# A change to a kernel

A Trainium2 kernel in raw Bass. Each change is traced through the code before it is run; then its result is given, and at the end why.

## The inputs

From the reference program:

~~~python
D_MODEL = 1024
BATCH = 1
SEQ = 512
DEPTH = 1
HEAD_DIM = 64
ROPE_THETA = 10000.0
NORM_EPS = 1e-6
NEG_INF = -1e30
DIFF_HEADS = 4
DIFF_V_DIM = 2 * HEAD_DIM
DIFF_WIDTH = DIFF_HEADS * DIFF_V_DIM
Q_BLOCK = 128
NSA_HEADS = 8
NSA_KV_GROUPS = 2
NSA_HEADS_PER_GROUP = NSA_HEADS // NSA_KV_GROUPS
NSA_WIDTH = NSA_HEADS * HEAD_DIM
KV_COLS = NSA_KV_GROUPS * HEAD_DIM
CMP_BLOCK = 32
CMP_STRIDE = 16
CMP_HIDDEN = 4 * HEAD_DIM
SLC_BLOCK = 64
SLC_TOPK = 16
WINDOW = 512
NSA_Q_BLOCK = 64
N_BRANCHES = 3
MIX_WIDTH = DIFF_WIDTH + NSA_WIDTH
IN_COLS = 2 * DIFF_HEADS * 2 * HEAD_DIM + DIFF_WIDTH + NSA_WIDTH + 6 * KV_COLS + NSA_HEADS * N_BRANCHES
D_FF = ((8 * D_MODEL + 3 * 256 - 1) // (3 * 256)) * 256
DEPTH_2 = 2
N_EVEN = (DEPTH_2 + 1) // 2
N_ODD = DEPTH_2 // 2
D_CONV_A = D_MODEL // 2
N_FOX_HEADS = (D_MODEL // 2) // HEAD_DIM
D_FOX = N_FOX_HEADS * HEAD_DIM
SHORT_CONV_WIDTH = 3
CONFORMER_CONV_WIDTH = 31
BLOCK_Q = 128
_FF_RAW = -(-8 * D_MODEL // 3)
OFF_GB = 0
def setup_inputs(seed=0):
    out = dict(first_inputs(seed))
    for name, value in second_inputs(seed + 1).items():
        if name != "x":
            out[name + "_2"] = value
    return out
def setup_inputs(seed=0):
    import zlib
    import numpy as np
    out = dict(_drawn_inputs(seed))
    spreads = {}
    factors = {'lambda_q2': 8.0,
     'k_cmp_pos': 8.0,
     'b_pw1_2': 5.798,
     'b_dw_2': 3.237,
     'ln_b_2': 6.635,
     'b_pw2_2': 3.814}
    for name, (base, spread) in spreads.items():
        noise = np.random.default_rng([zlib.crc32(name.encode()), seed]).standard_normal(out[name].shape)
        drawn = base * np.exp(spread * noise) if base else spread * noise
        out[name] = jnp.asarray(drawn.astype(out[name].dtype))
    for name, factor in factors.items():
        out[name] = (out[name] * factor).astype(out[name].dtype)
    return out
~~~

## The kernel

This version passes the check below. Parts that the changes do not touch are left out, as marked.

~~~python
import math
from contextlib import ExitStack, contextmanager
import numpy as np
import concourse.bass as bass
from concourse import mybir
P = 128
S = 512
D = 1024
KC = D // P
NB = S // P
HD = 64
F = 2816
FC = F // P
CMP_STRIDE, CMP_LEN = 16, 32
NCMP = (S - CMP_LEN) // CMP_STRIDE + 1
TAPS = 31
NEG = -1e30
EPS_RMS, EPS_LN = 1e-6, 1e-5
LAM_INIT = 0.8 - 0.6 * math.exp(-0.3 * 0)
UNIT, DOWN_UNIT = 8, FC // 2
# ... lines 21 to 26 left out
A_BANKS = [("kc", 0), ("vc", 1), ("vg_0", 2), ("vg_1", 3), ("vg_2", 5), ("vg_3", 4), ("nq0", 1), ("nq1", 0), ("nq2", 2), ("hidden", 4),
           ("nq3", 3), ("ks", 5), ("kw", 1), ("dq0", 0), ("dq1", 2), ("dq2", 3), ("dq3", 5), ("dk0", 1), ("turned", 0), ("w2", 2),
           ("dk1", 3), ("dk2", 5), ("dk3", 1), ("dv_0", 2), ("dv_1", 3), ("dv_2", 4), ("dv_3", 5)]
A_BANK = dict(A_BANKS)
ROPES = ["kc", "nq0", "nq1", "nq2", "nq3", "ks", "kw", "dq0", "dq1", "dq2", "dq3", "dk0", "dk1", "dk2", "dk3"]
TOKEN_MAJOR = [f"{v}_{b}" for v in ("vg", "dv") for b in range(4)]
VG = 2 * P + 24
# ... lines 34 to 49 stand in the diff
    return name[0] == "v"
F32, F32R, BF16 = mybir.dt.float32, mybir.dt.float32r, mybir.dt.bfloat16
ALU = mybir.AluOpType
ACT = mybir.ActivationFunctionType
# ... lines 54 to 59 left out
COL, NCOL = {}, 0
for _name, _n in _COLS:
    COL[_name] = NCOL
    NCOL += _n
_TABS = [("ident", P), ("causal", P), ("cmp_mask", NB * 32), ("cmp_keep", 32)]
TAB, NTAB = {}, 0
# ... lines 66 to 68 left out
class Count:
    def __init__(self):
        self.base, self.reg, self.per = {}, None, {}
    def now(self, name, more=0):
        value = self.base.get(name, 0) + more
        return self.reg * self.per[name] + value if self.reg is not None and name in self.per else value
    def take(self, name, n=1):
        self.base[name] = self.base.get(name, 0) + n
        return self.now(name)
    @contextmanager
    def loop(self, engine, times, **per):
        start = dict(self.base)
        with engine.Fori(0, times) as i:
            self.reg, self.per = i, per
            yield i
        for name, value in self.base.items():
            assert value - start.get(name, 0) == per.get(name, 0), name
            self.base[name] = start.get(name, 0) + times * (value - start.get(name, 0))
        self.reg, self.per = None, {}
DIFF_STEPS = [("diff", h, 0, i) for h in range(4) for i in reversed(range(NB))]
NSA_STEPS = [("nsa", n, b, i) for n in range(4) for b in (1, 2) for i in reversed(range(NB))]
STEPS = DIFF_STEPS + NSA_STEPS
# ... lines 91 to 104 left out
OPEN = 4
SUMS = KC - 2
TURNED_BY_ACT = (1, 2, 3)
def two_blocks(nc, xt, cols_in, tabs_in, angles_in, w8, w11, out):
    ctx = ExitStack()
    with ctx:
        def sb(name, shape, dt=F32, where=None):
            return (where or ctx).enter_context(nc.sbuf_tensor(name, shape, dt))
        def sem(name):
            return ctx.enter_context(nc.semaphore(name))
        x = sb("x", [P, KC, S])
        cols = sb("cols", [P, NCOL])
        tabs = sb("tabs", [P, NTAB])
        ones = sb("ones", [P, P])
# ... lines 119 to 121 left out
        squares = sb("squares", [P, 2, S])
        total = sb("total", [P, S])
        scale_row = sb("scale_row", [P, S])
        variance = sb("variance", [P, NB])
        root = sb("root", [P, NB])
        scale_col = sb("scale_col", [P, NB])
        tmp = sb("tmp", [P, 2, S])
# ... lines 129 to 138 left out
        region = ExitStack()
# ... lines 140 to 143 left out
        region = ExitStack()
# ... lines 145 to 147 left out
        region = ExitStack()
        m_mix = sb("m_mix", [P, KC, S], F32, region)
        region.close()
        region = ExitStack()
# ... lines 152 to 175 left out
        region = ExitStack()
# ... lines 177 to 188 left out
        region.close()
        region = ExitStack()
        forget = sb("forget", [8, 5, S], F32, region)
        region.close()
# ... lines 193 to 204 stand in the diff
        ident = tabs[:, TAB["ident"]:TAB["ident"] + P]
        weights_landed = [sem(f"weights_landed_{j}") for j in range(RAW)]
        x_landed = [sem(f"x_landed_{j}") for j in range(4)]
        cols_landed, tabs_landed, decay_landed, stored = (
# ... lines 209 to 216 stand in the diff
            sem(s) for s in ("pair_scored", "pair_transposed", "pair_mixed"))
        pair_maxed, coef_ready, pair_copied_dve, head_done = (
            sem(s) for s in ("pair_maxed", "coef_ready", "pair_copied_dve", "head_done"))
        later_set = sem("later_set")
# ... lines 221 to 227 stand in the diff
        rope_parted_cos = sem("rope_parted_cos")
        set_up, rope_parted, rope_added, angles_scaled, partner_read = (
# ... lines 230 to 242 stand in the diff
        rope_shifted, tok_high, v_out, hid_silu, hid_high, cmp_exped, cmp_turned = (
            sem(s) for s in ("rope_shifted", "tok_high", "v_out", "hid_silu", "hid_high", "cmp_exped", "cmp_turned"))
        exped, turned_act, diff_squared, diff_rooted = (
            sem(s) for s in ("exped", "turned_act", "diff_squared", "diff_rooted"))
        silu_ready, hidden_high, forget_act, sigmoid_ready, ln_silu = (
            sem(s) for s in ("silu_ready", "hidden_high", "forget_act", "sigmoid_ready", "ln_silu"))
        def col(name, j=0, n=1):
            return cols[:, bass.ds(j + COL[name], n)]
# ... lines 251 to 254 left out
        def block_tokens(kind, j, halves):
            a, first = divmod(j, 8)
# ... lines 257 to 275 left out
        def _(sp):
            sp.dma_start(cols[:], cols_in).then_inc(cols_landed, 16)
            n = Count()
            at = {UNIT: 0, DOWN_UNIT: 0}
# ... lines 280 to 285 left out
            for tiles, count in SEGMENTS:
                source = w8 if tiles == UNIT else w11
# ... lines 288 to 297 left out
                first = at[tiles] + peel
# ... lines 299 to 309 left out
        def _(pool):
            n = Count()
            def split(tiles, j):
                slot, w = j % SLOTS, tiles * P
                pool.wait_ge(weights_landed[j % RAW], n.take(f"landed_{j % RAW}", 16))
                if n.base.get("units", 0) >= SLOTS:
                    pool.wait_ge(unit_done, n.now("units", 1 - SLOTS))
# ... lines 317 to 320 left out
                nc.gpsimd.tensor_tensor(w_lo[:, slot, 0:w], raw[:, j % RAW, 0:w], w_hi[:, slot, 0:w].bitcast(F32),
                                        ALU.subtract).then_inc(units_split, 1)
            def add_norm():
                n.take("post_scaled")
# ... lines 325 to 330 stand in the diff
                    if combined_by_dve(t):
                        continue
                    pool.wait_ge(coef_ready, t + 1)
                    if kind == "diff":
# ... lines 335 to 337 left out
                        nc.gpsimd.tensor_tensor(e_ring[:, 0, t % 4, 0:w], e_ring[:, 0, t % 4, 0:w], e_ring[:, 1, t % 4, 0:w],
                                                ALU.add).then_inc(weighed, 1)
                    else:
                        nc.gpsimd.tensor_tensor(e_ring[:, :, t % 4, 0:w], e_ring[:, :, t % 4, 0:w],
                                                coef[:, c:c + 2].unsqueeze(2).to_broadcast([P, 2, w]), ALU.mult).then_inc(weighed, 1)
            ends, u = [], 0
            for tiles, count in SEGMENTS:
# ... lines 345 to 350 stand in the diff
                    ends.append((tiles, u + count, None))
                u += count
            for tiles, end, action in ends:
                count = end - n.base.get("units", 0)
                peel = SLOTS if n.base.get("units", 0) == 0 else 0
                for j in range(peel):
                    split(tiles, j)
                times, rest = divmod(count - peel, SLOTS)
# ... lines 359 to 370 left out
        def _(pe):
            n = Count()
            def three(out_ap, lhs, rhs, first, last):
                pe.matmul(out_ap, lhs[0], rhs[0], start=first, stop=False)
                pe.matmul(out_ap, lhs[0], rhs[1], start=False, stop=False)
                return pe.matmul(out_ap, lhs[1], rhs[0], start=False, stop=last)
# ... lines 377 to 380 left out
            def next_bank():
                g = n.base.get("group", 0)
                if g >= 4:
                    pe.wait_ge(evacuated, n.now("group", -3))
                n.take("group")
                return g % 4
            def feature_unit(h, tiles=UNIT, first=True, last=True, bank=None, width=S, k_wait=None):
                w = next_unit()
                for t in range(tiles):
                    if k_wait is not None:
                        pe.wait_ge(h_low, k_wait + t + 1)
                    mm = three(psum[:, bank, 0:width], [w[0](t), w[1](t)], h(t), first and t == 0,
                               last and t == tiles - 1)
                mm.then_inc(unit_done, 1)
# ... lines 395 to 400 left out
            def col_stat():
                pe.wait_ge(summed, n.take("summed", SUMS))
                add_columns(total, True, False)
                pe.wait_ge(squared, n.take("squared", KC))
                add_columns(squares[:, (KC - 1) % 2, :], False, True)
            def post_stat():
                stay_warm(1, STAT_ROW)
                col_stat()
                stay_warm(1, STAT_ROW, blocks=2)
                row_stat()
                stay_warm(4, STAT_COL)
            def add_columns(source, first, last):
                for b in range(NB):
# ... lines 414 to 426 stand in the diff
                    mm = pe.matmul(psum[:, STAT_ROW, b * P:(b + 1) * P], scale_col[:, b:b + 1].to_broadcast([P, P]),
                                   ident, start=True, stop=True)
                mm.then_inc(row_spread, 1)
            def opening(stat, order=tuple(range(KC))):
                banks, units = [], []
                for u in range(OPEN):
                    banks.append(next_bank())
                    units.append(next_unit())
# ... lines 435 to 439 left out
                for t in range(KC - 2):
                    pe.wait_ge(h_low, start + t + 1)
# ... lines 442 to 451 left out
            def turn(behind=1):
# ... lines 453 to 456 left out
                for b in range(NB):
                    mm = pe.transpose(psum[:, 4 + r % 2, b * P:(b + 1) * P], tmp[:, r % 2, b * P:(b + 1) * P], ident)
                mm.then_inc(partnered, 1)
                n.take("partners")
            def project(order):
                opening(True)
                turned = 0
                for j in range(len(order)):
                    if j >= OPEN:
                        feature_unit(h_of, bank=next_bank())
                    upto = 1 if j < OPEN else min(j, turned + 2)
                    while j >= OPEN - 1 and turned < upto:
                        if turned_chunk(order[turned]):
                            turn(max(j, OPEN - 1) - turned)
                        turned += 1
                for t in range(turned, len(order) - 1):
                    if turned_chunk(order[t]):
                        turn(len(order) - 1 - t)
# ... lines 475 to 652 left out
            def turn_hidden():
                pe.wait_ge(hid_read, 1)
                bank = free_bank("turned")
                for m in range(2):
                    for kind in range(2):
                        place = slice(m * P + kind * HD, m * P + (kind + 1) * HD)
                        mm = pe.matmul(psum[:, bank, place], hid_rows[:, kind, m * P:(m + 1) * P], both_halves[:], start=True, stop=True)
                mm.then_inc(hid_turned, 1)
            def second_layer():
# ... lines 662 to 666 left out
                for g in range(2):
                    part = slice((2 + g) * CMP, (2 + g) * CMP + NCMP)
                    for m in range(2):
                        mm = three(psum[0:NCMP, bank, HD + g * HD:2 * HD + g * HD], [hid_hi[:, m, part], hid_lo[:, m, part]],
                                   [w[0](2 + m)[:, 0:HD], w[1](2 + m)[:, 0:HD]], m == 0, m == 1)
                mm.then_inc(unit_done, 1)
            def cmp_scores(i):
# ... lines 674 to 676 left out
                for head in range(8):
                    g = head // 4
                    mm = pe.matmul(psum[:, 6 + g, CMP * (head % 4):CMP * (head % 4) + NCMP],
# ... lines 680 to 682 left out
            def cmp_turn(i):
# ... lines 684 to 686 left out
                for g in range(2):
                    mm = pe.transpose(psum[:, 6 if i == NB - 1 else 0, g * P:(g + 1) * P], e_ring[:, 0, i, g * P:(g + 1) * P], ident)
# ... lines 689 to 736 left out
            project(B_ORDER)
            pe.wait_ge(decay_landed, 16 * 8)
            fox_attention(fox_rows(), e_ring_b, t_ring_b, {1: 2, 2: 2, 3: 2, 4: 2, 5: 1})
            pe.wait_ge(row_done, len(fox_rows()))
# ... lines 741 to 773 stand in the diff
        @block.scalar
        def _(act):
            n = Count()
            def copy(out_ap, in_ap, **kw):
                return nc.scalar.activation(out_ap, in_ap, ACT.Copy, **kw)
            def square(j, source):
                if j >= 3:
                    act.wait_ge(summed, n.base.get("summed", 0) + j - 2)
                place = total[:] if j == 0 else squares[:, 1, :] if j == KC - 1 else psum[:, 4 + j % 2, :]
# ... lines 783 to 795 stand in the diff
                        act.wait_ge(x_ready, n.take("x_ready"))
                        copy(h_hi[:, c, :], x[:, c, :], scale=col(pre, c)).then_inc(h_high, 1)
                    if c:
                        square(c - 1, x[:, c - 1, :])
                roots()
            def outputs(m, k, bias=None):
                load_sqrt()
                for c in range(KC - 1):
                    act.wait_ge(evacuated, n.take("evacuated"))
                    square(c, m[:, c, :])
                act.wait_ge(unit_done, NORMS_AT[k])
                act.wait_ge(summed, n.base.get("summed", 0) + KC - 3)
# ... lines 808 to 825 left out
            def pair_attention(extra):
                for t in range(len(STEPS) + PAIR_MIX + 2):
# ... lines 828 to 834 left out
                    if t < len(STEPS):
                        c, w = step_col(t), (STEPS[t][3] + 1) * P
                        for m in range(2):
                            act.wait_ge(pair_maxed, 2 * t + m + 1)
                            nc.scalar.activation(e_ring[:, m, t % 4, 0:w], e_ring[:, m, t % 4, 0:w], ACT.Exp, scale=-1.0,
                                                 bias=neg_max[:, c + m:c + m + 1], accum_out=row_sum[:, c + m:c + m + 1])\
# ... lines 841 to 847 left out
            def fox_attention(rows, e, t_out, maxima, sums):
                for t in range(len(rows) + LAG_TURN + 1):
                    if t < len(rows):
# ... lines 851 to 854 left out
                        nc.scalar.activation(e[:, 0, t % 4, 0:(i + 1) * P], psum[:, t % 4, 0:(i + 1) * P], ACT.Exp,
                                             bias=maxima[:, t:t + 1], accum_out=sums[:, t:t + 1]).then_inc(exped, 1)
# ... lines 857 to 898 left out
            for b in range(NB):
                bank, scale = A_BANK[f"vg_{b}"], scale_col[:, b:b + 1]
# ... lines 901 to 954 left out
            for c in range(4):
                act.wait_ge(mix_step, 5 * (c + 1))
                if c == 0:
                    act.wait_ge(unit_done, NORMS_AT[1] + len(B_ORDER))
                copy(h_hi[:, c, :], y_conv[:, c, :]).then_inc(h_high, 1)
            fox_attention(fox_rows(), e_ring_b, t_ring_b, neg_max_b, row_sum_b)
            turn_outputs(4, 4)
            outputs(m_mix, 2)
            norm("ffn_pre_0")
            swiglu(m_ffn, 3)
# ... lines 965 to 1002 stand in the diff
            act.wait_ge(x_ready, 1)
        @block.vector
        def _(dve):
            n = Count()
            v = nc.vector
            def add_square(c):
                if c == 0:
                    return
                dve.wait_ge(squared, n.take("squared", 2 if c == 1 else 1))
                if c >= 2:
                    dve.wait_ge(summed, n.now("summed"))
                v.tensor_tensor(total[:], total[:], psum[:, 4 + c % 2, :], ALU.add).then_inc(summed, 1)
                n.take("summed")
            def root_and_spread():
                dve.wait_ge(rooted, n.take("rooted"))
                v.reciprocal(scale_col[:], root[:]).then_inc(col_ready, 1)
                dve.wait_ge(row_spread, n.take("row_spread"))
            def stat(columns=2):
                dve.wait_ge(column_added, n.take("column_added", columns))
                v.tensor_scalar(variance[:], psum[:, STAT_COL, 0:NB], 1.0 / D, EPS_RMS, ALU.mult, ALU.add).then_inc(col_scaled, 1)
                root_and_spread()
# ... lines 1024 to 1035 stand in the diff
                                       ALU.mult, ALU.subtract).then_inc(h_low, 1)
                n.take("h_low")
            def norm(m, post, pre):
                for c in range(KC + 2):
                    if c < KC:
                        if c >= 2:
                            dve.wait_ge(x_ready, n.base.get("x_ready", 0) + c - 1)
                        v.scalar_tensor_tensor(tmp[:, c % 2, :], m[:, c, :], col(post, c), psum[:, STAT_ROW, :],
                                               ALU.mult, ALU.mult).then_inc(post_scaled, 1)
                        n.take("post_scaled")
                        if c == 0:
                            dve.wait_ge(post_scaled, n.now("post_scaled"))
                            v.tensor_tensor(x[:, 0, :], x[:, 0, :], tmp[:, 0, :], ALU.add).then_inc(x_ready, 1)
# ... lines 1049 to 1057 left out
            def group(u=1):
                bank = n.base.get("evacuated", 0) % 4
                dve.wait_ge(unit_done, n.take("unit_done", u))
                n.take("evacuated")
                return psum[:, bank, :]
            def outputs(m, units, bias=None):
                for c in range(KC):
                    source = group(units)
# ... lines 1066 to 1343 left out
            for j, name in enumerate(B_ORDER):
# ... lines 1345 to 1388 left out
                elif which in ("q", "k"):
# ... lines 1390 to 1392 left out
                    place = q_fox if which == "q" else k_fox
                    scale = HD ** -0.5 if which == "q" else 1.0
# ... lines 1395 to 1398 left out
                    ins.then_inc(evacuated, 1)
                if j and turned_chunk(B_ORDER[j - 1]):
                    partner(B_ORDER[j - 1], j - 1)
            for c in range(4):
                dve.wait_ge(h_high, n.take("h_high"))
                v.tensor_tensor(h_lo[:, c, :], y_conv[:, c, :], h_hi[:, c, :].bitcast(F32), ALU.subtract).then_inc(h_low, 1)
                n.take("h_low")
            fox_attention(fox_rows(), e_ring_b, t_ring_b, neg_max_b, row_sum_b, inv_sum_b)
            turn_outputs(4, 4)
            outputs(m_mix, 1)
# ... lines 1409 to 1464 stand in the diff
                        .then_inc(h_low, 1)
                    n.take("h_low")
            outputs(m_mix, 1, "b_pw2")
            norm(m_mix, "mix_post_1", "ffn_pre_1")
            swiglu(m_ffn)
            norm(m_ffn, "ffn_post_1", None)
def shape_tables():
    inv = (1.0 / (np.float32(10000.0) ** (np.arange(0, HD, 2, dtype=np.float32) / np.float32(HD)))).astype(np.float32)
# ... lines 1473 to 1476 left out
    t[:, TAB["ident"]:TAB["ident"] + P] = np.eye(P)
    t[:, TAB["causal"]:TAB["causal"] + P] = np.where(np.arange(P)[None, :] <= np.arange(P)[:, None], 0.0, NEG)
    token = np.arange(S).reshape(NB, P).T
    end = np.arange(32) * CMP_STRIDE + CMP_LEN - 1
    seen = (end[None, None, :] <= token[:, :, None]) & (np.arange(32) < NCMP)
    t[:, TAB["cmp_mask"]:TAB["cmp_mask"] + NB * 32] = np.where(seen, 0.0, NEG).reshape(P, NB * 32)
    t[:, TAB["cmp_keep"]:TAB["cmp_keep"] + 32] = seen[:, 0, :]
# ... lines 1484 to 1489 stand in the diff
    return out
def lay_out(a):
    a = {k: np.asarray(v) for k, v in a.items()}
    w_in = a["w_in"][0]
    nq = 12 * P
    order = np.concatenate([np.arange(nq)] + [np.arange(nq + HD * (c + 4 * g), nq + HD * (c + 4 * g) + HD)
                                              for c in range(4) for g in range(2)] + [np.arange(nq + 8 * HD, w_in.shape[1])])
    w_in = pad_columns(w_in[:, order], 23 * P)
    all8 = slice(0, 8)
    w2 = np.zeros((P, 8, P), np.float32)
    k2, v2 = a["k_cmp_w2"][0].reshape(2, P, HD), a["v_cmp_w2"][0].reshape(2, P, HD)
# ... lines 1501 to 1504 left out
    wide = []
# ... lines 1506 to 1524 left out
    def swiglu(gate, up, w_down):
        for f in range(FC):
            wide.extend([tiles_of(gate, all8, f), tiles_of(up, all8, f)])
        for c in range(KC):
            down.extend([tiles_of(w_down, slice(DOWN_UNIT * h, DOWN_UNIT * (h + 1)), c) for h in range(2)])
    rows = np.concatenate([np.arange(4 * P)] + [np.arange(4 * P + HD * head, 4 * P + HD * head + HD) for c in range(4) for head in (c, c + 4)])
    wide += [tiles_of(a["w_out"][0][rows], all8, c) for c in range(KC)]
    swiglu(a["w_gate"][0], a["w_up"][0], a["w_down"][0])
    w = pad_columns(a["w_in_2"][0], 25 * P)
# ... lines 1534 to 1541 stand in the diff
    def put(name, vector):
        vector = vector.reshape(-1, P).T
        cols[:, COL[name]:COL[name] + vector.shape[1]] = vector
    for name, source in (("attn_pre", a["attn_pre_norm"][0]), ("attn_post", a["attn_post_norm"][0]),
                         ("ffn_pre", a["ffn_pre_norm"][0]), ("ffn_post", a["ffn_post_norm"][0]),
                         ("b_pw1", a["b_pw1_2"][0]), ("b_dw", a["b_dw_2"][0]), ("ln_g", a["ln_g_2"][0]),
# ... lines 1548 to 1557 left out
    for name, source in (("k_pos", a["k_cmp_pos"][0]), ("v_pos", a["v_cmp_pos"][0])):
# ... lines 1559 to 1580 left out
~~~

## The check

Each version is built for the chip and then run in the instruction-level simulator with its race detector on. The run must end, and the outputs must be finite and agree with the reference within bounds. A version can fail by a data race, a semaphore race, a deadlock, NaN or inf, wrong values, a read of memory that it has not written, or a refusal by the build. The simulator fills memory that was never written with NaN and refuses most reads of bytes that still belong to an earlier tile.

## Change 1, to the kernel above

~~~diff
--- before.py
+++ after.py
@@ -34,16 +34,23 @@
 CMP = 32
 B_ORDER = ["f"] + [f"{w}{c}" for c in range(4) for w in ("gc", "xa", "gb")] + [f"{w}{c}" for w in "vqk" for c in range(4)]
 B_CHUNK = {**{f"{w}{c}": 4 * j + c for j, w in enumerate(("gb", "gc", "xa", "q", "k", "v")) for c in range(4)}, "f": 24}
+CONV_DVE, CONV_PE = (0, 1, 2, 3), (4, 5, 6, 7)
+CONFORMER = ["g0", "v0", "g1", "v1", "g2", "v2", "g3", "v3", "g4", "v4", "g5", "v5", "c4a", "c4b",
+             "g6", "v6", "c5a", "c5b", "g7", "v7", "c6a", "c6b", "c7a", "c7b"]
+CENTRED_WHOLE = (2, 3)
+LN_ORDER = (0, 4, 1, 5, 2, 6, 3, 7)
+LN_BY_POOL = 6
+SUM_AFTER = {1: 19, 2: 20, 3: 23, 4: 24, 5: 28}
+SHIFT, REACH = 8, 15
+OP = S + TAPS - 1 - SHIFT
+TAP_BANK, HIGH_BANK, PIVOT_BANK, SIGMOID_BANK = 4, 5, 6, 7
 SEGMENTS = [(UNIT, A_UNITS + KC + 2 * FC), (DOWN_UNIT, 2 * KC),
             (UNIT, len(B_ORDER) + KC + 2 * FC), (DOWN_UNIT, 2 * KC),
-            (UNIT, 2 * KC + KC + 2 * FC), (DOWN_UNIT, 2 * KC)]
+            (UNIT, len(CONFORMER) + KC + 2 * FC), (DOWN_UNIT, 2 * KC)]
 _A, _B = A_UNITS + KC, len(B_ORDER) + KC
 _FFN = 2 * FC + 2 * KC
-NORMS_AT = [_A, _A + _FFN, _A + _FFN + _B, _A + 2 * _FFN + _B, _A + 2 * _FFN + _B + 3 * KC, _A + 3 * _FFN + _B + 3 * KC]
-CONV_PE = (5, 6, 7)
-CONV_ORDER = [0, 1, 2, 5, 3, 6, 4, 7]
-CONV_PACE = 10
-DIAGONALS = 40
+NORMS_AT = [_A, _A + _FFN, _A + _FFN + _B, _A + 2 * _FFN + _B, _A + 2 * _FFN + _B + len(CONFORMER) + KC, _A + 3 * _FFN + _B + len(CONFORMER) + KC]
+CONFORMER_AT = NORMS_AT[3]
 def a_done(name):
     return A_STREAM.index(name) + 1
 def turned_chunk(name):
@@ -193,12 +200,12 @@
         region = ExitStack()
         glu = sb("glu", [P, KC, S + TAPS - 1], F32, region)
         y_dw = sb("y_dw", [P, KC, S], F32, region)
-        diag_hi = sb("diag_hi", [P, DIAGONALS, P], F32R, region)
-        diag_lo = sb("diag_lo", [P, DIAGONALS, P], F32R, region)
-        glu_hi = sb("glu_hi", [P, len(CONV_PE), S + TAPS - 1], F32R, region)
-        glu_lo = sb("glu_lo", [P, len(CONV_PE), S + TAPS - 1], F32R, region)
-        taps_hi = sb("taps_hi", [P, len(CONV_PE) * TAPS], F32R, region)
-        taps_lo = sb("taps_lo", [P, len(CONV_PE) * TAPS], F32, region)
+        op_hi = sb("op_hi", [P, len(CONV_PE), 2, OP], F32R, region)
+        op_lo = sb("op_lo", [P, len(CONV_PE), 2, OP], F32R, region)
+        glu_lo = sb("glu_lo", [P, 2, S], F32R, region)
+        square_sum = sb("square_sum", [P, S], F32, region)
+        ln_mean = sb("ln_mean", [P, NB], F32, region)
+        ln_less = sb("ln_less", [P, NB], F32, region)
         region.close()
         psum = ctx.enter_context(nc.psum_tensor("psum", [P, 8, 512], F32))
         STAT_ROW, STAT_COL = 6, 7
@@ -209,8 +216,8 @@
             sem(s) for s in ("cols_landed", "tabs_landed", "decay_landed", "stored"))
         unit_taken, high_split, units_split = sem("unit_taken"), sem("high_split"), sem("units_split")
         x_ready = sem("x_ready")
-        unit_done, column_added, row_added, row_turned, row_spread, partnered, conv_done, tap_used = (
-            sem(s) for s in ("unit_done", "column_added", "row_added", "row_turned", "row_spread", "partnered", "conv_done", "tap_used"))
+        unit_done, column_added, row_spread, partnered, pivot_added, ln_columns, mean_spread = (
+            sem(s) for s in ("unit_done", "column_added", "row_spread", "partnered", "pivot_added", "ln_columns", "mean_spread"))
         lam_summed, hid_turned, cmp_scored, cmp_transposed = (
             sem(s) for s in ("lam_summed", "hid_turned", "cmp_scored", "cmp_transposed"))
         pair_scored, pair_transposed, pair_mixed = (
@@ -221,7 +228,7 @@
         pair_exped, pair_copied_act, second_weighed, weighed, combined = (
             sem(s) for s in ("pair_exped", "pair_copied_act", "second_weighed", "weighed", "combined"))
         scored, transposed, mixed, o_turned = (sem(s) for s in ("scored", "transposed", "mixed", "o_turned"))
-        row_out = sem("row_out")
+        sum_added, squares_added = sem("sum_added"), sem("squares_added")
         evacuated, summed, col_scaled, col_ready, row_ready = (
             sem(s) for s in ("evacuated", "summed", "col_scaled", "col_ready", "row_ready"))
         post_scaled, h_low = sem("post_scaled"), sem("h_low")
@@ -230,13 +237,14 @@
             sem(s) for s in ("set_up", "rope_parted", "rope_added", "angles_scaled", "partner_read"))
         tok_turned, tok_placed, tok_low, vc_read, w2_read, pads_set = (
             sem(s) for s in ("tok_turned", "tok_placed", "tok_low", "vc_read", "w2_read", "pads_set"))
-        conv_chunk, glu_low, taps_split = sem("conv_chunk"), sem("glu_low"), sem("taps_split")
+        conv_chunk, glu_low, chunk_joined = sem("conv_chunk"), sem("glu_low"), sem("chunk_joined")
+        mean_ready, ln_step, mean_taken = sem("mean_ready"), sem("ln_step"), sem("mean_taken")
         hid_low, cmp_step, cmp_weighed = (sem(s) for s in ("hid_low", "cmp_step", "cmp_weighed"))
         maxed, coef_step, turned_dve, row_done, diff_step = (
             sem(s) for s in ("maxed", "coef_step", "turned_dve", "row_done", "diff_step"))
         hidden, hidden_low, mix_step, forget_step, glu_ready, tapped, centred, normed = (
             sem(s) for s in ("hidden", "hidden_low", "mix_step", "forget_step", "glu_ready", "tapped", "centred", "normed"))
-        glu_high, diag_ready = sem("glu_high"), sem("diag_ready")
+        glu_high, op_placed, conv_moved, ln_squared = (sem(s) for s in ("glu_high", "op_placed", "conv_moved", "ln_squared"))
         h_high, squared, rooted, lam_exped, gates_ready = (
             sem(s) for s in ("h_high", "squared", "rooted", "lam_exped", "gates_ready"))
         hid_read = sem("hid_read")
@@ -325,6 +333,13 @@
                 for c in range(1, KC):
                     pool.wait_ge(post_scaled, n.take("post_scaled"))
                     nc.gpsimd.tensor_tensor(x[:, c, :], x[:, c, :], tmp[:, c % 2, :], ALU.add).then_inc(x_ready, 1)
+            def add_chunk(k):
+                c = LN_ORDER[k]
+                pool.wait_ge(centred, k + 1)
+                nc.gpsimd.tensor_tensor(total[:], (y_dw[:, LN_ORDER[0], :] if k == 1 else total[:]), y_dw[:, c, :], ALU.add)\
+                    .then_inc(sum_added, 1)
+                pool.wait_ge(ln_squared, k + 1)
+                nc.gpsimd.tensor_tensor(square_sum[:], square_sum[:], squares[:, k % 2, :], ALU.add).then_inc(squares_added, 1)
             def weigh_pairs():
                 for t, (kind, head, b, i) in enumerate(STEPS):
                     c, w = step_col(t), (i + 1) * P
@@ -345,6 +360,10 @@
                 cuts = [(at + SLOTS, add_norm) for at in NORMS_AT[:-1] if u < at + SLOTS <= u + count]
                 if u == 0:
                     cuts.insert(0, (A_UNITS + SLOTS, weigh_pairs))
+                if u == CONFORMER_AT:
+                    at_norm = cuts.pop(0)
+                    sums = [(u + at, lambda k=k: add_chunk(k)) for k, at in SUM_AFTER.items()]
+                    cuts = [at_norm] + sums + cuts
                 for at, action in cuts:
                     ends.append((tiles, at, action))
                 if (cuts or [(None, None)])[-1][0] != u + count:
@@ -414,13 +433,6 @@
                     mm = pe.matmul(psum[:, STAT_COL, b:b + 1], source[:, b * P:(b + 1) * P], ones[:, 0:1],
                                    start=first and b == 0, stop=last and b == NB - 1, skip_group_check=True)
                 mm.then_inc(column_added, 1)
-            def add_row(source, first, last, bank=STAT_COL):
-                pe.matmul(psum[:, bank, :], ones[:], source, start=first, stop=last).then_inc(row_added, 1)
-            def row_to_column():
-                pe.wait_ge(row_out, n.take("row_out"))
-                for b in range(NB):
-                    mm = pe.matmul(psum[:, STAT_COL, b:b + 1], total[0:1, b * P:(b + 1) * P], ones[0:1, 0:1], start=True, stop=True)
-                mm.then_inc(row_turned, 1)
             def row_stat():
                 pe.wait_ge(col_ready, n.take("col_ready"))
                 for b in range(NB):
@@ -741,33 +753,40 @@
             turn_outputs(o_fox, 4, n.base["h_low"])
             w_out()
             swiglu()
-            def conv(j):
-                pe.wait_ge(glu_low, j + 1)
-                for k in range(TAPS):
-                    d = j * TAPS + k
-                    pe.wait_ge(diag_ready, 2 * (d + 1))
-                    d %= DIAGONALS
-                    three(psum[:, 4 + j % 2, :], [diag_hi[:, d, :], diag_lo[:, d, :]],
-                          [glu_hi[:, j, k:k + S], glu_lo[:, j, k:k + S]], k == 0, k == TAPS - 1)\
-                        .then_inc(tap_used, 1)
-            def add_means(first, last):
-                for c in range(first, last):
-                    pe.wait_ge(conv_chunk, c + 1)
-                    add_row(y_dw[:, CONV_ORDER[c], :], c == 0, c == KC - 1)
-            project("-" * 4)
-            with n.loop(pe, 3, units_split=4, group=4):
-                for u in range(4):
+            def conv_unit(c, g):
+                j = c - CONV_PE[0]
+                bank = next_bank()
+                pe.wait_ge(op_placed, 4 * (2 * j + g + 1))
+                feature_unit(lambda k: [op_hi[:, j, g, REACH + k:REACH + k + S], op_lo[:, j, g, REACH + k:REACH + k + S]], bank=bank)
+            def pivot():
+                pe.wait_ge(conv_chunk, 1)
+                pe.matmul(psum[:, PIVOT_BANK, :], ones[:], y_dw[:, LN_ORDER[0], :], start=True, stop=True).then_inc(pivot_added, 1)
+            def ln_add(source, place, first=False, last=False):
+                for b in range(NB):
+                    mm = pe.matmul(psum[:, STAT_COL, 4 * place + b:4 * place + b + 1], source[:, b * P:(b + 1) * P], ones[:, 0:1],
+                                   start=first and b == 0, stop=last and b == NB - 1, skip_group_check=True)
+                mm.then_inc(ln_columns, 1)
+            project("-" * OPEN)
+            for name in CONFORMER[OPEN:]:
+                if name[0] == "c":
+                    conv_unit(int(name[1]), "ab".index(name[2]))
+                else:
                     feature_unit(h_of, bank=next_bank())
-            conv(0)
-            add_means(0, 3)
-            conv(1)
-            add_means(3, 5)
-            conv(2)
-            add_means(5, KC)
-            for c in range(KC):
-                pe.wait_ge(squared, n.take("squared"))
-                add_row(squares[:, c % 2, :], c == 0, c == KC - 1, STAT_ROW)
-            row_to_column()
+                if name == "v5":
+                    pivot()
+            pe.wait_ge(sum_added, LN_BY_POOL - 1)
+            ln_add(total, 0, first=True)
+            pe.wait_ge(squares_added, LN_BY_POOL - 1)
+            ln_add(square_sum, 1)
+            for k in range(LN_BY_POOL, KC):
+                pe.wait_ge(centred, k + 1)
+                ln_add(y_dw[:, LN_ORDER[k], :], 0)
+                pe.wait_ge(ln_squared, k + 1)
+                ln_add(squares[:, k % 2, :], 1, last=k == KC - 1)
+            pe.wait_ge(mean_ready, 1)
+            for b in range(NB):
+                mm = pe.matmul(psum[:, HIGH_BANK, b * P:(b + 1) * P], ln_mean[:, b:b + 1].to_broadcast([P, P]), ident, start=True, stop=True)
+            mm.then_inc(mean_spread, 1)
             row_stat()
             w_out()
             swiglu()
@@ -783,13 +802,10 @@
                 nc.scalar.activation(place, source, ACT.Square).then_inc(squared, 1)
             def load_sqrt():
                 nc.scalar.activation(spare[:], ones[:, 0:1], ACT.Sqrt)
-            def roots(of_row=False, sums=SUMS):
-                if of_row:
-                    act.wait_ge(row_turned, n.take("row_turned"))
-                else:
-                    n.take("summed", sums)
-                    act.wait_ge(col_scaled, n.take("col_scaled"))
-                nc.scalar.activation(root[:], psum[:, STAT_COL, 0:NB] if of_row else variance[:], ACT.Sqrt).then_inc(rooted, 1)
+            def roots(sums=SUMS):
+                n.take("summed", sums)
+                act.wait_ge(col_scaled, n.take("col_scaled"))
+                nc.scalar.activation(root[:], variance[:], ACT.Sqrt).then_inc(rooted, 1)
             def norm(pre):
                 for c in range(KC + 1):
                     if c < KC:
@@ -965,38 +981,71 @@
             norm("mix_pre_1")
             def gate(c):
                 act.wait_ge(evacuated, n.take("evacuated"))
-                nc.scalar.activation(squares[:, 0, :], tmp[:, 0, :], ACT.Sigmoid, bias=col("b_pw1", c + KC)).then_inc(sigmoid_ready, 1)
+                if c:
+                    act.wait_ge(glu_ready, c + 1)
+                nc.scalar.activation(psum[:, SIGMOID_BANK, :], tmp[:, 0, :], ACT.Sigmoid, bias=col("b_pw1", c + KC)).then_inc(sigmoid_ready, 1)
                 n.take("evacuated")
-            def diagonals(first, last):
-                for d in range(first, last):
-                    if d >= DIAGONALS:
-                        act.wait_ge(tap_used, d - DIAGONALS + 1)
-                    copy(diag_hi[:, d % DIAGONALS, :], ident, scale=col("w_dw", CONV_PE[0] * TAPS + d)).then_inc(diag_ready, 1)
-                    copy(diag_lo[:, d % DIAGONALS, :], ident, scale=taps_lo[:, d:d + 1]).then_inc(diag_ready, 1)
-            act.wait_ge(taps_split, 2)
-            for c in range(KC):
+            def place(c):
+                j = c - CONV_PE[0]
+                act.wait_ge(glu_ready, c + 2)
+                if j:
+                    act.wait_ge(glu_low, j)
+                copy(psum[:, HIGH_BANK, :].bitcast(F32R), glu[:, c, TAPS - 1:]).then_inc(glu_high, 1)
+                act.wait_ge(glu_high, j + 1)
+                for g in range(2):
+                    rows, others = slice(g * HD, (g + 1) * HD), slice((1 - g) * HD, (2 - g) * HD)
+                    high = psum[rows, HIGH_BANK, :]
+                    copy(op_hi[rows, j, g, TAPS - 1:OP], high[:, 0:OP - TAPS + 1]).then_inc(op_placed, 1)
+                    copy(op_hi[others, j, g, TAPS - 1 - SHIFT:OP], high).then_inc(op_placed, 1)
+                    if g == 0:
+                        act.wait_ge(glu_low, j + 1)
+                    low = glu_lo[rows, j % 2, :].bitcast(F32)
+                    copy(op_lo[rows, j, g, TAPS - 1:OP], low[:, 0:OP - TAPS + 1]).then_inc(op_placed, 1)
+                    copy(op_lo[others, j, g, TAPS - 1 - SHIFT:OP], low).then_inc(op_placed, 1)
+            def move(c):
+                for g in range(2):
+                    rows, others = slice(g * HD, (g + 1) * HD), slice((1 - g) * HD, (2 - g) * HD)
+                    act.wait_ge(unit_done, CONFORMER_AT + CONFORMER.index(f"c{c}{'ab'[g]}") + 1)
+                    copy(y_dw[rows, c, REACH:S], psum[others, n.base["evacuated"] % 4, 0:S - REACH]).then_inc(conv_moved, 1)
+                    n.take("evacuated")
+            def ln_square(k):
+                act.wait_ge(centred, k + 1)
+                if k >= 3:
+                    act.wait_ge(squares_added, k - 2)
+                nc.scalar.activation(squares[:, k % 2, :] if k else square_sum[:], y_dw[:, LN_ORDER[k], :], ACT.Square).then_inc(ln_squared, 1)
+            for c in range(5):
                 gate(c)
-                if c in CONV_PE:
-                    act.wait_ge(glu_ready, c + 2)
-                    copy(glu_hi[:, c - CONV_PE[0], :], glu[:, c, :]).then_inc(glu_high, 1)
-                diagonals(DIAGONALS * c // KC, DIAGONALS * (c + 1) // KC)
-            diagonals(DIAGONALS, len(CONV_PE) * TAPS)
+            place(4)
+            gate(5)
+            place(5)
+            move(4)
+            ln_square(0)
+            gate(6)
+            place(6)
+            ln_square(1)
+            ln_square(2)
+            move(5)
+            gate(7)
+            place(7)
             load_sqrt()
-            for c in range(KC):
-                act.wait_ge(centred, c + 1)
-                if c >= 2:
-                    act.wait_ge(row_added, KC + c - 1)
-                nc.scalar.activation(squares[:, c % 2, :], y_dw[:, c, :], ACT.Square).then_inc(squared, 1)
-            roots(True)
+            ln_square(3)
+            move(6)
+            ln_square(4)
+            ln_square(5)
+            move(7)
+            ln_square(6)
+            ln_square(7)
+            act.wait_ge(ln_step, 3)
+            nc.scalar.activation(root[:], variance[:], ACT.Sqrt).then_inc(rooted, 1)
             for c in range(KC):
                 act.wait_ge(normed, c + 1)
                 if c >= 2:
-                    act.wait_ge(h_low, 6 * KC + c - 1)
+                    act.wait_ge(h_low, 7 * KC + c - 1)
                 nc.scalar.activation(squares[:, c % 2, :], tmp[:, c % 2, :], ACT.Silu, scale=col("ln_g", c),
                                      bias=col("ln_b", c)).then_inc(ln_silu, 1)
                 act.wait_ge(ln_silu, c + 1)
                 copy(h_hi[:, c, :], squares[:, c % 2, :]).then_inc(h_high, 1)
-            act.wait_ge(h_low, 7 * KC)
+            act.wait_ge(h_low, 8 * KC)
             outputs(m_mix, 4, "b_pw2")
             norm("ffn_pre_1")
             swiglu(m_ffn, 5)
@@ -1024,12 +1073,6 @@
             def keep_row():
                 v.tensor_copy(scale_row[:], psum[:, STAT_ROW, :]).then_inc(row_ready, 1)
                 dve.wait_ge(row_ready, n.take("row_ready"))
-            def row_stat(eps, bank):
-                n.take("squared", KC)
-                dve.wait_ge(row_added, n.take("row_added", KC))
-                v.tensor_scalar(total[0:1, :], psum[0:1, bank, :], 1.0 / D, eps, ALU.mult, ALU.add).then_inc(row_out, 1)
-                root_and_spread()
-                keep_row()
             def low_part(c, pre):
                 dve.wait_ge(h_high, n.take("h_high"))
                 v.scalar_tensor_tensor(h_lo[:, c, :], x[:, c, :], col(pre, c), h_hi[:, c, :].bitcast(F32),
@@ -1409,56 +1452,111 @@
             norm(m_mix, "mix_post_0", "ffn_pre_0")
             swiglu(m_ffn)
             norm(m_ffn, "ffn_post_0", "mix_pre_1")
-            v.memset(glu[:, :, 0:TAPS - 1], 0.0).then_inc(glu_ready, 1)
-            first, last = COL["w_dw"] + CONV_PE[0] * TAPS, COL["w_dw"] + KC * TAPS
-            v.tensor_copy(taps_hi[:], cols[:, first:last]).then_inc(taps_split, 1)
-            dve.wait_ge(taps_split, 1)
-            v.tensor_tensor(taps_lo[:], cols[:, first:last], taps_hi[:].bitcast(F32), ALU.subtract).then_inc(taps_split, 1)
-            def glu_chunk(c):
-                v.tensor_tensor(tmp[:, 0, :], group(), scale_row[:], ALU.mult).then_inc(evacuated, 1)
-                v.tensor_tensor(tmp[:, 1, :], group(), scale_row[:], ALU.mult).then_inc(evacuated, 1)
-                dve.wait_ge(sigmoid_ready, n.take("sigmoid_ready"))
-                dve.wait_ge(evacuated, n.now("evacuated"))
-                v.scalar_tensor_tensor(glu[:, c, TAPS - 1:TAPS - 1 + S], tmp[:, 1, :], col("b_pw1", c), squares[:, 0, :], ALU.add, ALU.mult)\
-                    .then_inc(glu_ready, 1)
-                if c in CONV_PE:
-                    j = c - CONV_PE[0]
-                    dve.wait_ge(glu_high, j + 1)
-                    v.tensor_tensor(glu_lo[:, j, :], glu[:, c, :], glu_hi[:, j, :].bitcast(F32), ALU.subtract).then_inc(glu_low, 1)
-            def conv_taps(first, last):
-                for t in range(first, last):
+            v.memset(op_hi[:, :, :, 0:TAPS - 1].bitcast(F32), 0.0)
+            v.memset(op_lo[:, :, :, 0:TAPS - 1].bitcast(F32), 0.0)
+            v.memset(y_dw[:, CONV_PE[0]:KC, 0:REACH], 0.0)
+            v.memset(glu[:, 0:len(CONV_DVE), 0:TAPS - 1], 0.0).then_inc(glu_ready, 1)
+            def conv_taps(count):
+                acc = psum[:, TAP_BANK, :]
+                for t in range(n.base.get("taps", 0), n.take("taps", count)):
                     c, k = divmod(t, TAPS)
                     if k == 0:
                         dve.wait_ge(glu_ready, c + 2)
-                        v.tensor_scalar(y_dw[:, c, :], glu[:, c, 0:S], col("w_dw", c * TAPS), col("b_dw", c), ALU.mult, ALU.add)\
-                            .then_inc(tapped, 1)
-                    else:
+                        if c - 1 in CENTRED_WHOLE:
+                            dve.wait_ge(centred, LN_ORDER.index(c - 1) + 1)
+                        elif c:
+                            dve.wait_ge(conv_chunk, c)
+                        if c in CENTRED_WHOLE:
+                            dve.wait_ge(pivot_added, 1)
+                            v.tensor_scalar(acc, psum[:, PIVOT_BANK, :], -1.0 / P, col("b_dw", c), ALU.mult, ALU.add).then_inc(tapped, 1)
+                        else:
+                            v.tensor_scalar(acc, glu[:, c, 0:S], col("w_dw", c * TAPS), col("b_dw", c), ALU.mult, ALU.add).then_inc(tapped, 1)
+                    if k or c in CENTRED_WHOLE:
                         dve.wait_ge(tapped, n.take("tapped"))
-                        v.scalar_tensor_tensor(y_dw[:, c, :], glu[:, c, k:k + S], col("w_dw", c * TAPS + k), y_dw[:, c, :],
-                                               ALU.mult, ALU.add).then_inc(conv_chunk if k == TAPS - 1 else tapped, 1)
-            def conv_out(j):
-                dve.wait_ge(tap_used, (j + 1) * TAPS)
-                v.tensor_scalar(y_dw[:, CONV_PE[j], :], psum[:, 4 + j % 2, :], col("b_dw", CONV_PE[j]), None, ALU.add)\
-                    .then_inc(conv_chunk, 1)
-            for c in range(KC):
-                glu_chunk(c)
-                conv_taps(CONV_PACE * c, CONV_PACE * (c + 1))
-            conv_taps(CONV_PACE * KC, 112)
-            conv_out(0)
-            conv_taps(112, 142)
-            conv_out(1)
-            conv_taps(142, CONV_PE[0] * TAPS)
-            conv_out(2)
-            dve.wait_ge(row_added, n.take("row_added", KC))
-            for c in range(KC):
-                v.scalar_tensor_tensor(y_dw[:, c, :], psum[:, STAT_COL, :], -1.0 / D, y_dw[:, c, :], ALU.mult, ALU.add)\
-                    .then_inc(centred, 1)
-            row_stat(EPS_LN, STAT_ROW)
+                        last = k == TAPS - 1
+                        done = (centred if c in CENTRED_WHOLE else conv_chunk) if last else tapped
+                        v.scalar_tensor_tensor(y_dw[:, c, :] if last else acc, glu[:, c, k:k + S], col("w_dw", c * TAPS + k), acc,
+                                               ALU.mult, ALU.add).then_inc(done, 1)
+            def centre(c):
+                dve.wait_ge(pivot_added, 1)
+                v.scalar_tensor_tensor(y_dw[:, c, :], psum[:, PIVOT_BANK, :], -1.0 / P, y_dw[:, c, :], ALU.mult, ALU.add).then_inc(centred, 1)
+            def glu_chunk(c, taps=0):
+                v.tensor_tensor(tmp[:, 0, :], group(), scale_row[:], ALU.mult).then_inc(evacuated, 1)
+                if c:
+                    dve.wait_ge(glu_ready, c + 1)
+                v.tensor_tensor(tmp[:, 1, :], group(), scale_row[:], ALU.mult).then_inc(evacuated, 1)
+                conv_taps(taps)
+                dve.wait_ge(sigmoid_ready, n.take("sigmoid_ready"))
+                dve.wait_ge(evacuated, n.now("evacuated"))
+                v.scalar_tensor_tensor(glu[:, c, TAPS - 1:TAPS - 1 + S], tmp[:, 1, :], col("b_pw1", c), psum[:, SIGMOID_BANK, :],
+                                       ALU.add, ALU.mult).then_inc(glu_ready, 1)
+                if c in CONV_PE:
+                    j = c - CONV_PE[0]
+                    conv_taps(taps)
+                    dve.wait_ge(glu_high, j + 1)
+                    if j >= 2:
+                        dve.wait_ge(op_placed, 8 * (j - 1))
+                    v.tensor_tensor(glu_lo[:, j % 2, :], glu[:, c, TAPS - 1:], psum[:, HIGH_BANK, :], ALU.subtract).then_inc(glu_low, 1)
+            def conv_out(c):
+                j = c - CONV_PE[0]
+                for g in range(2):
+                    rows = slice(g * HD, (g + 1) * HD)
+                    bank = group()
+                    dve.wait_ge(conv_moved, 2 * j + g + 1)
+                    v.scalar_tensor_tensor(y_dw[rows, c, :], bank[rows, :], cols[rows, COL["b_dw"] + c:COL["b_dw"] + c + 1], y_dw[rows, c, :],
+                                           ALU.add, ALU.add).then_inc(evacuated, 1)
+                dve.wait_ge(evacuated, n.now("evacuated"))
+                centre(c)
+            glu_chunk(0)
+            glu_chunk(1, 2)
+            conv_taps(7)
+            glu_chunk(2, 2)
+            conv_taps(12)
+            glu_chunk(3, 2)
+            conv_taps(12)
+            glu_chunk(4, 1)
+            conv_taps(11)
+            glu_chunk(5, 1)
+            dve.wait_ge(conv_chunk, 1)
+            centre(0)
+            conv_taps(2 * TAPS - n.base["taps"])
+            conv_out(4)
+            dve.wait_ge(conv_chunk, 2)
+            centre(1)
+            conv_taps(12)
+            glu_chunk(6, 1)
+            conv_taps(10)
+            conv_out(5)
+            conv_taps(3 * TAPS - n.base["taps"])
+            conv_taps(6)
+            glu_chunk(7, 1)
+            conv_taps(11)
+            conv_out(6)
+            conv_taps(4 * TAPS - n.base["taps"])
+            conv_out(7)
+            dve.wait_ge(ln_columns, 2 * (KC - LN_BY_POOL + 1))
+            v.tensor_scalar(ln_mean[:], psum[:, STAT_COL, 0:NB], 1.0 / D, None, ALU.mult).then_inc(mean_ready, 1)
+            v.tensor_scalar(variance[:], psum[:, STAT_COL, NB:2 * NB], 1.0 / D, EPS_LN, ALU.mult, ALU.add).then_inc(ln_step, 1)
+            dve.wait_ge(mean_ready, 1)
+            v.scalar_tensor_tensor(ln_less[:], ln_mean[:], -1.0, ln_mean[:], ALU.mult, ALU.mult).then_inc(ln_step, 1)
+            dve.wait_ge(ln_step, 2)
+            v.tensor_tensor(variance[:], variance[:], ln_less[:], ALU.add).then_inc(ln_step, 1)
+            dve.wait_ge(rooted, n.take("rooted"))
+            v.reciprocal(scale_col[:], root[:]).then_inc(col_ready, 1)
+            def less_mean(c):
+                v.tensor_tensor(y_dw[:, c, :], y_dw[:, c, :], psum[:, HIGH_BANK, :], ALU.subtract).then_inc(mean_taken, 1)
+            dve.wait_ge(mean_spread, 1)
+            less_mean(0)
+            less_mean(1)
+            dve.wait_ge(row_spread, n.take("row_spread"))
             for c in range(KC + 1):
                 if c < KC:
+                    dve.wait_ge(mean_taken, c + 1)
                     if c >= 2:
                         dve.wait_ge(ln_silu, c - 1)
-                    v.tensor_tensor(tmp[:, c % 2, :], y_dw[:, c, :], scale_row[:], ALU.mult).then_inc(normed, 1)
+                    v.tensor_tensor(tmp[:, c % 2, :], y_dw[:, c, :], psum[:, STAT_ROW, :], ALU.mult).then_inc(normed, 1)
+                if c + 2 < KC:
+                    less_mean(c + 2)
                 if c:
                     dve.wait_ge(h_high, n.take("h_high"))
                     v.tensor_tensor(h_lo[:, c - 1, :], squares[:, (c - 1) % 2, :], h_hi[:, c - 1, :].bitcast(F32), ALU.subtract)\
@@ -1484,6 +1582,17 @@
     return angles, t
 def tiles_of(w, rows, cols):
     return w.reshape(-1, P, w.shape[1])[rows, :, cols * P:(cols + 1) * P].transpose(1, 0, 2)
+def tap_tiles(w_dw, c, g):
+    out = np.zeros((P, SHIFT, P), np.float32)
+    ch = np.arange(HD)
+    taps = w_dw.reshape(TAPS, D)[:, c * P + g * HD:c * P + (g + 1) * HD]
+    for k in range(SHIFT):
+        for s in range(2):
+            for r in range(2):
+                tap = k + SHIFT * s
+                if r or tap < REACH:
+                    out[HD * (s ^ g) + ch, k, HD * (1 - (r ^ g)) + ch] = taps[tap + REACH * r]
+    return out
 def pad_columns(w, n):
     out = np.zeros((w.shape[0], n), w.dtype)
     out[:, :w.shape[1]] = w
@@ -1534,8 +1643,12 @@
     wide += [tiles_of(w, all8, B_CHUNK[name]) for name in B_ORDER]
     wide += [tiles_of(a["w_out_2"][0], all8, c) for c in range(KC)]
     swiglu(a["w_ffn_in_2"][0][:, :F], a["w_ffn_in_2"][0][:, F:], a["w_ffn_out_2"][0])
-    for c in range(KC):
-        wide += [tiles_of(a["w_pw1_2"][0], all8, KC + c), tiles_of(a["w_pw1_2"][0], all8, c)]
+    for name in CONFORMER:
+        c = int(name[1])
+        if name[0] == "c":
+            wide.append(tap_tiles(a["w_dw_2"][0], c, "ab".index(name[2])))
+        else:
+            wide.append(tiles_of(a["w_pw1_2"][0], all8, (KC if name[0] == "g" else 0) + c))
     wide += [tiles_of(a["w_pw2_2"][0], all8, c) for c in range(KC)]
     swiglu(a["w_ffn_in_2"][1][:, :F], a["w_ffn_in_2"][1][:, F:], a["w_ffn_out_2"][1])
     cols = np.zeros((P, NCOL), np.float32)
~~~

### Trace

1. Hunks in order.
 - Constants: `CONFORMER` (24 units), `LN_ORDER`, `SUM_AFTER`, `OP`=534, four fixed banks (4, 5, 6, 7), longer `SEGMENTS` and `NORMS_AT`.
 - SBUF: `diag_*`, `glu_hi`, `taps_*` go; `op_hi`, `op_lo`, a two-slot `glu_lo`, `square_sum`, `ln_mean`, `ln_less` come.
 - Semaphores: row/tap ones go; pivot, LN, `op_placed`, `conv_moved`, `glu_low` ones stand.
 - Pool: `add_chunk` and its cuts.
 - PE: `add_row`, `row_to_column`, `conv` go; `conv_unit`, `pivot`, `ln_add` come.
 - ACT: `roots` loses the row form; new `gate`, `place`, `move`, `ln_square`; `h_low` waits move up by 8.
 - DVE: `row_stat` goes; new memsets, taps, centring, LN.
 - Host: `tap_tiles` and the new weight order.

2. Space. Old: diagonals 40960 B, `glu_hi`/`glu_lo` 13008 B, taps 744 B. New: `op_hi`+`op_lo` 2·4·2·534·4 = 34176 B, `glu_lo` 4096, `square_sum` 2048, 32 for the rest. The region shrinks.

3. Is the convolution algebra right? On `rows`, `op[x]=high[x-30]`; on `others`, `high[x-22]`. The operand starts at `REACH + k`, giving `high[t+k-15]` and `high[t+k-7]`, that is `high[t+tap-15]` with `tap=k+8s`. For r=1 the weight is `taps[tap+15]`, exact for output t, on block g. For r=0 the weight is `taps[tap]`, tap<15, on block 1-g, meant for t+15. `move` copies `psum[others, ..., 0:497]` to `y_dw[rows, c, 15:512]`; the first 15 columns are memset to zero and their missing terms are zeros too. Last column read is 15+7+511=533, inside 534. The arithmetic holds.

4. Are all `op` bytes written? DVE clears 0:30; ACT writes 30:534 on `rows` and 22:534 on `others`. Columns 22:30 are written twice, but `place` waits `glu_ready, c + 2`, and increments of `glu_ready` come after the memsets on DVE's strict FIFO. `glu`'s pad is cleared for chunks 0–3 only; later chunks are read from `TAPS - 1:`.

5. Bank rotation. PE: 12 glu units, c4a, c4b, g6, v6, c5a, c5b, g7, v7, c6a, c6b, c7a, c7b. DVE: glu 0–5, `conv_out(4)`, glu 6, `conv_out(5)`, glu 7, `conv_out(6)`, `conv_out(7)`. ACT gates and moves in the same order, two `evacuated` each. All three agree modulo 4. DVE waits `conv_moved, 2*j+g+1` before reading, so ACT and DVE reads of that bank are ordered.

6. Tap totals: 2, 9, 11, 23, 25, 37, 39, 50, 52, then 62, 74, 76, 86, 93, 99, 101, 112, 124. Chunk 0 finishes within the `conv_taps(12)` after glu 3, so `pivot` after v5 can meet `conv_chunk, 1`. Ordinary chunks give 30 `tapped` and take 30; chunks 2 and 3 give 31 and take 31. Chunk 3 waits `centred` 5. Centring goes 0, 4, 1, 5, 2, 6, 3, 7, equal to `LN_ORDER`.

7. Can the handshakes lock? glu 4 waits `glu_high` 1; ACT's `place(4)` needs `glu_ready` 6, raised first. `place` then needs `glu_low` 1, raised by DVE directly after. c4a needs `op_placed` 4, c5a 12, c7b 32; each `place` gives 8. `glu_lo` slot reuse at j=2 waits 8, at j=3 waits 16. `move(4)` stands after `place(5)`, whose units precede c4a on PE.

8. Pool cuts. After 19 splits `add_chunk(1)` needs `centred` 2 (units through c4b) and `ln_squared` 2 (behind `place(6)`, units through v6, the 16th). After 23, `ln_square(3)` needs v7, the 20th. After 24, `ln_square(4)` needs c6b, the 22nd. After 28, all 24 conformer units may be done; the 28th split waits `unit_done` up to 28-SLOTS. `opening` keeps `OPEN`=4 units taken together, so at least four slots are implied, and 24 suffices. The split loop bodies and `SLOTS` are left out.

9. `total` and `square_sum` are read back by Pool in the next add with no wait on `sum_added`. Is that stale? Each split waits on Pool for its own `high_split`, raised by an instruction that Pool issues after the add before it. A split stands between any two adds. PE reads `total` only after `sum_added` reaches 5, and `square_sum` only after `squares_added` reaches 5.

10. Squares slots: k≥3 waits `squares_added, k - 2`; k=7 waits 5, after slot 1's k=5 is consumed. `ln_columns`: 2+4=6, equal to 2·(8-6+1).

11. PSUM sharing. Bank 7 holds the sigmoid, then LN columns: `ln_add` follows c7b in PE order, and c7b waits `op_placed` 32, which follows the final sigmoid read. Only the first LN matmul has `start`; other columns find clear bits and overwrite, so place 1 is sound. Bank 6: pivot reads end before `row_stat`, which waits `col_ready`. Bank 5 gets the spread mean after `mean_ready`, past all `place` reads. Each DVE form has one PSUM tensor input.

12. Does bank 5 see two engines at once? After `glu_high, j + 1`, ACT runs `copy(op_hi[rows, ...], high...)` and the `others` copy before its `glu_low` wait, while DVE, gated by `glu_high`, reads `psum[:, HIGH_BANK, :]` for `glu_lo`. Nothing orders these reads. By the Trainium skill's PSUM page, ScalarE-read against VectorE-read on one bank and quadrant raises a collision on silicon. Both are reads, so no byte depends on their order; the exposure is a detector that counts read pairs as a bank conflict. This stays open as the principal risk. The next write of bank 5 waits `glu_low, j`.

13. `h_low` moved from 6·KC to 7·KC: deadlock? Earlier counts are five pre-norms and two `w_out` inputs, eight each: 56 = 7·KC, and LN brings 64. The B input shows its four conv increments with `turn_outputs(4, 4)`; the A counterpart is left out. The old smaller threshold was merely weaker. The new one is consistent.

14. LN numerics: with chunk 0's mean subtracted, mean and E[y²]-mean² are formed in fp32; `less_mean` subtracts the residual mean from all eight chunks, each awaited by `mean_taken, c + 1`. The pivot uses 1/P over 128 channels. Removed `squared`, `row_added`, `row_ready` counts vanish on every side together.

15. Weighing. Algebra, counts, slots and coverage close. The riskiest access is the bank 5 read pair, unordered though harmless to bytes; a conflict check that includes reads would turn this into B. The riskiest write, `copy(psum[:, HIGH_BANK, :]...)`, is closed against DVE's read by `act.wait_ge(glu_low, j)`. A pass is the likelier forecast.

Verdict before the run: it passes the check (chance of passing: 64 in 100).

### Result

The version failed with a data race.

~~~text
PsumBankConflict: PSUM bank conflict (core 0): Activation READ(psum) and the earlier DVE READ(psum) both use PSUM bank 5, partitions 0-31, and nothing orders them: the earlier instruction is DVE instruction #1072 and engine Activation is only synchronized with DVE instructions through #1070.
Prior Instruction I-11044 : DVE TensorTensor wait:S[glu_high]>=1 out=[dt.float32r@glu_lo_set:[[1024, 128], [1, 512]]] in=[dt.float32@glu_set+2198:[[4336, 128], [1, 512]], dt.float32@psum_set+2560:[[4096, 128], [1, 512]]] op=AluOpType.subtract  update:S[glu_low]++1
Current Instruction I-8932 : ACT Activation wait:S[glu_high]>=1 out=[dt.float32r@op_hi_set+30:[[4272, 64], [1, 504]]] in=[dt.float32@psum_set+2560:[[4096, 64], [1, 504]], 0, 1, 0] func=ActivationFunctionType.Copy  update:S[op_placed]++1
~~~

## Trying a fix

Step 12 found it: in `place(4)`, ACT's 64-partition copy of PSUM bank 5 into `op_hi` and DVE #1072, the `glu_lo` subtraction, both wait only for `glu_high` 1. ACT is synchronized through #1070. Moving the `glu_low` wait ahead of both `g == 0` reads orders the pair for every chunk.

~~~diff
--- before.py
+++ after.py
@@ -993,4 +993,5 @@
                 copy(psum[:, HIGH_BANK, :].bitcast(F32R), glu[:, c, TAPS - 1:]).then_inc(glu_high, 1)
                 act.wait_ge(glu_high, j + 1)
+                act.wait_ge(glu_low, j + 1)
                 for g in range(2):
                     rows, others = slice(g * HD, (g + 1) * HD), slice((1 - g) * HD, (2 - g) * HD)
@@ -998,6 +999,4 @@
                     copy(op_hi[rows, j, g, TAPS - 1:OP], high[:, 0:OP - TAPS + 1]).then_inc(op_placed, 1)
                     copy(op_hi[others, j, g, TAPS - 1 - SHIFT:OP], high).then_inc(op_placed, 1)
-                    if g == 0:
-                        act.wait_ge(glu_low, j + 1)
                     low = glu_lo[rows, j % 2, :].bitcast(F32)
                     copy(op_lo[rows, j, g, TAPS - 1:OP], low[:, 0:OP - TAPS + 1]).then_inc(op_placed, 1)
~~~

All four ACT reads of bank 5 now follow DVE's read, and the next write already follows both. No count changes. DVE raises `glu_low` after `glu_high` and earlier `op_placed` counts only, so the earlier wait closes no cycle. The other fixed banks have no unordered pair in the printed lines. The remaining risk is a fault that this stop hid: left-out split and warming code, layer-norm values, or the `h_low` thresholds. Chance of passing: 77 in 100.

The patched version passed the check.

The pass confirms that ordering the two readers of bank 5 suffices; the patched version was not run on a chip. It cures the fault and gives up only the overlap of ACT's g=0 `high` copies with DVE's work up to the end of its subtraction. The forecast's "only" is false: DVE's `conv_taps(taps)`, between `glu_ready` and the `glu_high` wait, also waits for `tapped`, which DVE itself raises, so no cycle closes.

## Why change 1 failed

The Trainium skill's PSUM page gives the rule: ScalarE and VectorE may not access one bank and quadrant at the same time, reads included, so a shared wait on the producer is not enough. Before the change the staged copy was `glu_hi` in SBUF, where two readers do not conflict. A chip would likely be harmed: that page measured such read pairs raising `PSUM_COLLISION`, mostly with wrong data, and one semaphore value releases both readers here.

The trace in hindsight. Step 12 found the exact pair and cited the collision, then went wrong with "Both are reads, so no byte depends on their order" and left the outcome to whether a detector counts read pairs. The PSUM page says that colliding readers mostly get wrong data, and that the guard goes by bank and quadrant, not by address.

Step 15 repeated the error with "unordered though harmless to bytes" and forecast a pass. The deciding steps 3, 5, 6 and 7 hold, and the patched version's pass agrees with them. Step 13's count of 56 for `h_low` agrees with the printed lines, though its A part rests on left-out ones.

To carry over. When a change stages a value in a PSUM bank that ScalarE and VectorE both read, check that a semaphore orders the two readers; a shared wait on the producer releases them together, and read against read on one bank and quadrant is a conflict, like every other pair of accesses there by two different engines.
